# A change to a kernel

A Trainium2 kernel in Tile for eight cores. Each change is traced through the code before it is run; then its result is given, and at the end why.

## The inputs

From the reference program:

~~~python
D_MODEL = 1024
BATCH = 1
SEQ = 512
DEPTH = 1
HEAD_DIM = 64
A_HEADS = 4
A_VDIM = 2 * HEAD_DIM
B_HEADS = 8
B_KV_HEADS = 2
B_GROUP = B_HEADS // B_KV_HEADS
A_OUT = A_HEADS * A_VDIM
B_OUT = B_HEADS * HEAD_DIM
D_MIX = A_OUT + B_OUT
A_QK = A_HEADS * 2 * HEAD_DIM
B_Q = B_HEADS * HEAD_DIM
B_KV = B_KV_HEADS * HEAD_DIM
SPLITS = (A_QK, A_QK, A_OUT, B_Q, B_KV, B_KV)
D_IN_PROJ = sum(SPLITS)
Q_BLOCK = 128
GRID_W = 64
ROPE_THETA = 10000.0
EPS = 1e-6
N_EXPERTS = 32
TOP_K = 4
D_EXPERT = 1024
SWIGLU_LIMIT = 7.0
SWIGLU_ALPHA = 1.702
MOE_BLOCK = 256
kernel_name = "hymba_diffattn_axialgqa_moe_encoder"
_drawn_inputs = setup_float32
def setup_float32(seed: int = 0) -> dict:
    key = jax.random.key(0)
    ks = jax.random.split(key, 24)
    f = jnp.float32
    def nrm(k, shape, scale):
        return jax.random.normal(k, shape, f) * scale
    def gain(k, shape):
        return 1.0 + 0.02 * jax.random.normal(k, shape, f)
    L = DEPTH
    return {
        "x": jax.random.normal(ks[0], (BATCH, SEQ, D_MODEL), f),
        "norm1_g": gain(ks[1], (L, D_MODEL)),
        "w_in": nrm(ks[2], (L, D_MODEL, D_IN_PROJ), D_MODEL ** -0.5),
        "a_qnorm_g": gain(ks[3], (L, HEAD_DIM)),
        "a_knorm_g": gain(ks[4], (L, HEAD_DIM)),
        "a_lq1": nrm(ks[5], (L, HEAD_DIM), 0.1),
        "a_lk1": nrm(ks[6], (L, HEAD_DIM), 0.1),
        "a_lq2": nrm(ks[7], (L, HEAD_DIM), 0.1),
        "a_lk2": nrm(ks[8], (L, HEAD_DIM), 0.1),
        "a_subln_g": gain(ks[9], (L, A_VDIM)),
        "b_qnorm_g": gain(ks[10], (L, HEAD_DIM)),
        "b_knorm_g": gain(ks[11], (L, HEAD_DIM)),
        "w_out": nrm(ks[12], (L, D_MIX, D_MODEL), D_MIX ** -0.5),
        "norm2_g": gain(ks[13], (L, D_MODEL)),
        "router_w": nrm(ks[14], (L, D_MODEL, N_EXPERTS), D_MODEL ** -0.5),
        "router_b": nrm(ks[15], (L, N_EXPERTS), 0.01),
        "w_gate": nrm(ks[16], (L, N_EXPERTS, D_MODEL, D_EXPERT), D_MODEL ** -0.5),
        "b_gate": nrm(ks[17], (L, N_EXPERTS, D_EXPERT), 0.01),
        "w_up": nrm(ks[18], (L, N_EXPERTS, D_MODEL, D_EXPERT), D_MODEL ** -0.5),
        "b_up": nrm(ks[19], (L, N_EXPERTS, D_EXPERT), 0.01),
        "w_down": nrm(ks[20], (L, N_EXPERTS, D_EXPERT, D_MODEL), D_EXPERT ** -0.5),
        "b_down": nrm(ks[21], (L, N_EXPERTS, D_MODEL), 0.01),
    }
def setup_float32(seed=0):
    import zlib
    import numpy as np
    out = dict(_drawn_inputs(seed))
    spreads = {}
    factors = {'a_lq1': 98.944,
     'b_qnorm_g': 8.0,
     'b_knorm_g': 6.511,
     'b_gate': 8.0,
     'b_up': 23.065,
     'b_down': 8.0,
     'a_knorm_g': 3.071,
     'router_b': 2.729}
    for name, (base, spread) in spreads.items():
        noise = np.random.default_rng([zlib.crc32(name.encode()), seed]).standard_normal(out[name].shape)
        drawn = base * np.exp(spread * noise) if base else spread * noise
        out[name] = __import__('jax').numpy.asarray(drawn.astype(out[name].dtype))
    for name, factor in factors.items():
        out[name] = (out[name] * factor).astype(out[name].dtype)
    return out
def setup_inputs():
    return {k: jnp.asarray(v).astype(jnp.bfloat16) for k, v in setup_float32(0).items()}
~~~

## The kernel

This version passes the check below. Parts that the changes do not touch are left out, as marked.

~~~python
import math
import numpy as np
import concourse.bass as bass
import concourse.tile as tile
from concourse import mybir
F32 = mybir.dt.float32
I32 = mybir.dt.int32
F16 = mybir.dt.float16
BF16 = mybir.dt.bfloat16
ALU = mybir.AluOpType
ACTF = mybir.ActivationFunctionType
AX = mybir.AxisListType
E = mybir.EngineType
GROUPS = [list(range(8))]
CAP = 112
PACK = 256
NW = 16
EPS = 1e-6
DEPTH = 4
def input_shard_spec():
    ax = ("core_a", "core_b", "hbm")
    return {
        "w_gate": (None, ax, None, None),
        "w_up": (None, ax, None, None),
        "w_down": (None, ax, None, None),
        "b_gate": (None, ax, None),
        "b_up": (None, ax, None),
    }
# ... lines 29 to 44 left out
def kernel(tc, ins, outs):
    nc = tc.nc
    V, A, T, G, SP = nc.vector, nc.scalar, nc.tensor, nc.gpsimd, nc.sync
# ... lines 48 to 57 left out
    ):
        pp_cm = tc.psum_pool(name="ps", bufs=8)
        psum = {"pool": pp_cm.__enter__()}
        def bank(dt=F32, n=None):
            n = n or (512 if dt == F32 else 1024)
            return psum["pool"].tile([128, n], dt, tag="bank", name="bank")
        c16 = cp.tile([128, 268 + CAP], F16, name="c16")
        id16, upper = c16[:, 0:128], c16[:, 128:256]
        ones_ = cp.tile([128, 128], F16, name="ones_")
        ones16 = ones_[:]
        iota1 = c16[:, 256 : 256 + CAP]
        c32 = cp.tile([128, 256], F32, name="c32")
        id32, fold = c32[:, 0:128], c32[:, 128:256]
        rowp = cp.tile([74, 128], BF16, name="rowp")
        colp = cp.tile([128, 74], F32, name="colp")
        rw = cp.tile([128, 4, 32], BF16, name="rw")
        rw32 = cp.tile([128, 4, 32], F32, name="rw32")
        rb = cp.tile([128, 32], BF16, name="rb")
        xr = cp.tile([128, 512], BF16, name="xr")
        bd = cp.tile([32, 1024], BF16, name="bd")
        lq = cp.tile([1, 4, 64], BF16, name="lq")
        sel = cp.tile([128, 256], F16, name="sel")
        wz = cp.tile([128, 512], BF16, name="wz")
        iota1b = cp.tile([128, CAP], BF16, name="iota1b")
        id16b = cp.tile([128, 128], BF16, name="id16b")
        xb = cp.tile([128, 512], F32, name="xb")
        g_all = cp.tile([128, 4, 32], F16, name="g_all")
        h2_all = cp.tile([128, 4, 2, 512], BF16, name="h2_all")
# ... lines 86 to 97 left out
        def after(d, i):
            tc.add_manual_dep(
                d.ins, i.ins.name, mybir.DependencyInfo(mybir.DependencyClass.Sync, mybir.DependencyReason.DATA), reason="pace",
            )
        def stream(n, gate=None):
            for _ in range(min(n, len(order) - len(issued))):
                name, e, half, (ks, ns) = order[len(issued)]
                if (name, e, half) not in chunk:
                    chunk[name, e, half] = wp.tile([128, 8, 512], BF16, tag="w", name="wchunk")
                t = chunk[name, e, half]
                src = ins[name][0, e].rearrange("(k p) n -> p k n", p=128)[:, :, half * 512 : half * 512 + 512]
                d = SP.dma_start(out=t[:, ks, ns], in_=src[:, ks, ns])
                if len(issued) >= DEPTH:
                    after(d, issued[-DEPTH])
# ... lines 112 to 115 left out
        tick = cp.tile([1, 8], F32, name="tick")
        def sent(i):
            return G.memset(tick[:, i : i + 1], 0.0)
        def warm(n):
            w = bank()
            for _ in range(n):
                T.matmul(w[:], lhsT=id16, rhs=wz[:], start=True, stop=True)
        A.preload_act_table_set("natural_log_exp_and_others")
        if True:
            ap_cm = tc.sbuf_pool(name="attn", bufs=1)
            ap_ = ap_cm.__enter__()
            x_sb = wp.tile([128, 4, 1024], BF16, tag="w", name="x_sb")
            w_sb = wp.tile([128, 8, 448], BF16, tag="w", name="w_sb")
            wout = wp.tile([128, 8, 512], BF16, tag="w", name="wout")
            rope = ap_.tile([128, 2, 4, 2, 32], F32, name="rope")
            gain = ap_.tile([128, 4, 64], BF16, name="gain")
            g1row = ap_.tile([8, 128], BF16, name="g1row")
            xv = x_in.rearrange("(p t) d -> p t d", t=4)
            grow = ap_.tile([1, 4, 64], BF16, name="grow")
            def gain_row(eng, i, n):
                eng.dma_start(out=grow[:, i, :], in_=ins[n][:])
# ... lines 137 to 150 left out
            hd2 = (pid // 2) * 128
            for c0, off, n in (
                (0, o64 + 512, 64),
                (64, grp + 2048, 64),
# ... lines 155 to 158 left out
            ):
                SP.dma_start(out=w_sb[:, :, c0 : c0 + n], in_=wv[:, :, bass.ds(off, n)])
            wov = ins["w_out"][0].rearrange("(k p) n -> p k n", p=128)
            half_d = pid % 2
# ... lines 163 to 176 left out
            w16 = ap_.tile([128, 8, 448], F16, name="w16")
            g1big = ap_.tile([128, 8, 128], BF16, name="g1big")
            qkT = ap_.tile([128, 2, 512], F16, name="qkT")
            va = ap_.tile([128, 4, 192], F16, name="va")
            xT = ap_.tile([128, 8, 512], BF16, name="xT")
            junk = ap_.tile([128, 1024], BF16, name="junk")
            ss1 = ap_.tile([128, 4], F32, name="ss1")
            rx = ap_.tile([128, 4], F32, name="rx")
            epsb = ap_.tile([128, 4], F32, name="epsb")
            V.tensor_copy(out=id16b[:], in_=id16)
            pcol = bank(BF16)
            T.transpose(pcol[:, 0:8], g1row[:], id16b[0:8, 0:8])
            A.copy(g1big[:], pcol[:, 0:8].unsqueeze(2).to_broadcast([128, 8, 128]))
            for t in range(4):
                pt = bank(BF16)
                for k in range(8):
                    T.transpose(pt[:, k * 128 : k * 128 + 128], x_sb[:, t, k * 128 : k * 128 + 128], id16b[:])
                dst, src = xT[:, :, t * 128 : t * 128 + 128], pt[:].rearrange("p (k n) -> p k n", k=8)
                V.tensor_copy(out=dst, in_=src)
                A.activation(junk[:], x_sb[:, t, :], ACTF.Square, accum_out=ss1[:, t : t + 1])
                if t == 1:
                    pgain = bank()
                    T.matmul(pgain[:, 0:256], lhsT=ones_[0:1, :], rhs=grow[:].rearrange("p i f -> p (i f)"), start=True, stop=True)
                    A.copy(gain[:].rearrange("p i f -> p (i f)"), pgain[:, 0:256])
            gq = ap_.tile([128, 4, 64], F32, name="gq")
            gs_ = ap_.tile([128, 4, 64], F32, name="gs_")
            T1 = ap_.tile([128, 2, 4, 2, 64], F32, name="T1")
            T2 = ap_.tile([128, 2, 4, 2, 64], F32, name="T2")
# ... lines 205 to 223 left out
            V.tensor_scalar(out=epsb[:], in0=ss1[:], scalar1=EPS / 1024, scalar2=EPS * EPS, op0=ALU.mult, op1=ALU.add)
            for c0, n in ((256, 128), (384, 64)):
                V.tensor_tensor(out=w16[:, :, c0 : c0 + n], in0=w_sb[:, :, c0 : c0 + n], in1=g1big[:, :, 0:n], op=ALU.mult)
            A.activation(rx[:], ss1[:], ACTF.Ln, scale=1.0 / 1024, bias=EPS)
            A.activation(rx[:], rx[:], ACTF.Exp, scale=-0.5)
            def qk_proj(i):
                ws = slice(128 * i, 128 * i + 128)
                pq = bank()
                for t in range(4):
                    for k in range(8):
                        T.matmul(pq[:, t * 128 : t * 128 + 128], lhsT=xT[:, k, t * 128 : t * 128 + 128], rhs=w16[:, k, ws], start=k == 0, stop=k == 7)
                qk[i] = pq
            def v_proj(t0):
                pv = bank()
                for t in (t0, t0 + 1):
                    for k in range(8):
                        T.matmul(pv[:, (t - t0) * 192 : (t - t0) * 192 + 192], lhsT=xT[:, k, t * 128 : t * 128 + 128], rhs=w16[:, k, 256:448], start=k == 0, stop=k == 7)
                return pv
            def v_out(t0, pv):
                for t in (t0, t0 + 1):
                    A.activation(va[:, t, :], pv[:, (t - t0) * 192 : (t - t0) * 192 + 192], ACTF.Copy, scale=rx[:, t : t + 1])
            def rotate(i):
                pq = qk[i]
                sq = rp.tile([128, 512], F32, name="sq")
                A.activation(sq[:], pq[:], ACTF.Square)
                a = rp.tile([128, 512], F32, name="ra")
                b = rp.tile([128, 512], F32, name="rb_")
# ... lines 251 to 257 left out
                s = rp.tile([128, 8], F32, name="s8")
# ... lines 259 to 266 left out
            def finish_qk(i):
                qk16 = rp.tile([128, 4, 128], F16, name="qk16")
                V.tensor_tensor(
                    out=qk16[:].rearrange("p t (v f) -> p (t v) f", v=2),
                    in0=ra[i][:].rearrange("p (v f) -> p v f", v=8),
                    in1=s8[i][:].unsqueeze(2).to_broadcast([128, 8, 64]),
                    op=ALU.mult,
                )
                pt = bank(F16)
                for t in range(4):
                    T.transpose(pt[:, t * 128 : t * 128 + 128], qk16[:, t, :], id16)
                A.copy(qkT[:, i, :], pt[:, 0:512])
            warm(6)
            qk_proj(0)
# ... lines 281 to 297 left out
            lg_all = cp.tile([128, 4, 2, 33], F32, name="lg_all")
            o_send = cp.tile([128, 4, 2, 192], F16, name="o_send")
            o_recv = cp.tile([128, 8, 192], F16, name="o_recv")
            cc_cm = tc.collective(replica_groups=GROUPS, shared_outs=[o_recv[:], h2_all[:], lg_all[:]], sems=4)
            cc = cc_cm.__enter__()
            def send(cc, i, dst, src, **pattern):
                inc = cc.remote_dma_broadcast_einops(dst, src, remote_sem=cc.sems[i], **pattern)
                cc.wait_inc(cc.sems[i], inc, acquire=[dst])
            units = [(t, br) for t in range(4) for br in range(2)]
            with tc.sbuf_pool(name="sm", bufs=4) as sp_:
                Ps, dens, PTs = {}, {}, {}
                for i in range(len(units) + 3):
                    if i < 8:
                        t, br = units[i]
                        b0 = br * 64
                        s_ps = bank()
                        T.matmul(s_ps[:], lhsT=qkT[b0 : b0 + 64, 1, t * 128 : t * 128 + 128], rhs=qkT[b0 : b0 + 64, 0, :], start=True, stop=True)
                        nm = sp_.tile([128, 1], F32, name="nm")
                        V.tensor_reduce(out=nm[:], in_=s_ps[:], axis=AX.X, op=ALU.max, negate=True)
                        P = sp_.tile([128, 512], F16, name="P")
                        den = sp_.tile([128, 1], F32, name="den")
                        A.activation(P[:], s_ps[:], ACTF.Exp, bias=nm[:], accum_out=den[:])
                        Ps[i], dens[i] = P, den
                    if 0 <= i - 2 < 8:
                        j = i - 2
                        pt = bank(F16)
                        for kt in range(4):
                            T.transpose(pt[:, kt * 128 : kt * 128 + 128], Ps[j][:, kt * 128 : kt * 128 + 128], id16)
                        PT = sp_.tile([128, 512], F16, name="PT")
                        V.tensor_copy(out=PT[:], in_=pt[:, 0:512])
                        V.reciprocal(out=dens[j][:], in_=dens[j][:])
                        PTs[j] = PT
                    if 0 <= i - 3 < 8:
                        j = i - 3
                        t, br = units[j]
                        c0, cn = (0, 128) if br == 0 else (128, 64)
                        o_ps = bank()
                        for kt in range(4):
                            T.matmul(o_ps[:, 0:cn], lhsT=PTs[j][:, kt * 128 : kt * 128 + 128], rhs=va[:, kt, c0 : c0 + cn], start=kt == 0, stop=kt == 3)
                        A.activation(o_send[:, t, :, c0 : c0 + cn], o_ps[:, 0:cn].unsqueeze(1).to_broadcast([128, 2, cn]), ACTF.Copy, scale=dens[j][:])
            send(cc, 0, o_recv[:], o_send[:].rearrange("p t h f -> p (t h) f"), rearrange="R p S f -> S p R f")
            stream(9, sent(0))
# ... lines 340 to 342 left out
            pcol = bank(BF16)
            T.transpose(pcol[:, 0:73], rowp[0:73, :], id16b[0:73, 0:73])
            A.copy(colp[:, 0:73], pcol[:, 0:73])
            V.tensor_scalar(out=colp[:, 32:64], in0=colp[:, 32:64], scalar1=1.0, scalar2=None, op0=ALU.add)
            subg = colp[:, 72:73]
            lp = ap_.tile([128, 2, 64], F32, name="lp")
            ls = ap_.tile([128, 2], F32, name="ls")
            neglam = cp.tile([128, 1], F32, name="neglam")
            plq = bank()
            T.matmul(plq[:, 0:256], lhsT=ones_[0:1, :], rhs=lq[:].rearrange("p i f -> p (i f)"), start=True, stop=True)
            lq_ = ap_.tile([128, 128], F32, name="lq_")
            V.tensor_copy(out=lq_[:], in_=plq[:, 128:256])
# ... lines 355 to 361 left out
            junk = ap_.tile([128, 512], BF16, name="junk2")
            od = ap_.tile([128, 4, 128], F32, name="od")
            oc = ap_.tile([128, 4, 128], F16, name="oc")
            sso = ap_.tile([128, 4], F32, name="sso")
            orv = o_recv[:].rearrange("p (h c) f -> p h c f", c=2)
            V.scalar_tensor_tensor(out=od[:], in0=orv[:, :, 1, 0:128], scalar=neglam[:], in1=orv[:, :, 0, 0:128], op0=ALU.mult, op1=ALU.add)
            ob = ap_.tile([128, 8, 64], F16, name="ob")
            A.copy(ob[:], o_recv[:, :, 128:192])
            for j in range(2):
                A.activation(junk[:, j * 128 : j * 128 + 128], od[:, j, :], ACTF.Square, accum_out=sso[:, j : j + 1])
# ... lines 372 to 374 left out
            oT = ap_.tile([128, 8, 128], F16, name="oT")
# ... lines 376 to 380 left out
            y_ps = bank()
            def out_proj(j, first, last):
                T.matmul(y_ps[:], lhsT=oT[:, j, :], rhs=wout[:, j, :], start=first, stop=last)
            for j in range(4, 8):
                out_proj(j, j == 4, False)
            ptt = bank(F16)
            for j in range(4):
                T.transpose(ptt[:, j * 128 : j * 128 + 128], oc[:, j, :], id16)
            V.tensor_scalar(out=oT[:, 0:4, :], in0=ptt[:, 0:512].rearrange("p (j n) -> p j n", j=4), scalar1=subg, scalar2=None, op0=ALU.mult)
            for j in range(4):
                out_proj(j, False, j == 3)
            x1 = ap_.tile([128, 512], F32, name="x1")
            x1b = ap_.tile([128, 512], BF16, name="x1b")
            lgm = ap_.tile([128, 33], F32, name="lgm")
            xT1 = ap_.tile([128, 4, 128], F32, name="xT1")
            h2v = h2_all[:].rearrange("p t h f -> p (t h) f")
            for q in range(2):
                qs = slice(256 * q, 256 * q + 256)
                V.tensor_add(out=x1[:, qs], in0=y_ps[:, qs], in1=xr[:, qs])
                A.copy(x1b[:, qs], x1[:, qs])
                if q == 0:
                    send(cc, 1, h2v[:, :, qs], x1b[:, qs], repeat="R p f -> S p R f")
# ... lines 403 to 418 left out
        with tc.sbuf_pool(name="moe", bufs=1, reuse_waits="tile") as mp, tc.sbuf_pool(name="moe2", bufs=2, reuse_waits="tile") as mp2:
# ... lines 420 to 425 left out
            gu = [gu_.tile([128, 512], F32, name="gu%d" % i) for i in range(4)]
            def zero(t):
                T.matmul(t[:], lhsT=id16, rhs=wz[:], start=True, stop=True)
            for t in gu:
                zero(t)
            warm(4)
            Sgp = mp.tile([128, 4, 3 * CAP], F16, name="Sgp")
            Sg3 = mp.tile([128, 4, CAP], F16, name="Sg3")
            yT = mp.tile([128, 8, 3 * CAP], BF16, name="yT")
            G.memset(Sgp[:], 0.0)
            G.memset(yT[:], 0.0)
            mine = bass.ds(pid * 4, 4)
            lgs = mp.tile([128, 4, 33], F32, name="lgs")
            lg = mp.tile([128, 4, 32], F32, name="lg")
            r2 = mp.tile([128, 4], F32, name="r2")
            top = mp.tile([128, 4, 8], F32, name="top")
# ... lines 442 to 444 left out
            h2n = mp.tile([128, 4, 2, 512], BF16, name="h2n")
# ... lines 446 to 457 left out
            wu = {k[1:]: v for k, v in chunk.items() if k[0] == "w_up"}
            wd = {k[1:]: v for k, v in chunk.items() if k[0] == "w_down"}
            mask = mp.tile([128, 4, 4], F16, name="mask")
            V.tensor_tensor(out=mask[:], in0=lg[:, :, mine], in1=top[:, :, 3:4].to_broadcast([128, 4, 4]), op=ALU.is_ge)
            rk = bank()
            mv = mask[:].rearrange("p t e -> p (t e)")
            T.matmul(rk[:, 0:16], lhsT=upper, rhs=mv, start=True, stop=False, skip_group_check=True)
            for t in range(4):
                n = 4 - t
                T.matmul(
                    rk[:, 4 * (t + 1) : 20].rearrange("p (t e) -> p t e", e=4),
                    lhsT=ones16,
                    rhs=mask[:, t : t + 1, :].to_broadcast([128, n, 4]),
                    start=False, stop=t == 3, skip_group_check=True,
                )
            rank1 = mp.tile([128, 16], F32, name="rank1")
            rank16 = mp.tile([128, 16], F16, name="rank16")
            gself = mp.tile([128, 16], F32, name="gself")
            cnt = mp.tile([1, 5], I32, name="cnt")
            V.tensor_scalar(out=cnt[:, 0:4], in0=rk[0:1, 16:20], scalar1=1.0, scalar2=float(CAP), op0=ALU.max, op1=ALU.min)
            V.scalar_tensor_tensor(out=rank1[:], in0=rk[:, 0:16], scalar=1.0, in1=mv, op0=ALU.add, op1=ALU.mult)
            tot = mp.tile([128, 4], F32, name="tot")
            V.tensor_copy(out=tot[:], in_=rk[:, 16:20])
            pg1 = [bank(), bank()] + [pa.tile([128, 512], F32, tag="pc%d" % j, name="pc%d" % j) for j in range(2)]
            for t in pg1:
                zero(t)
            spare_n = mp.tile([1, 1], F32, name="spare_n")
            V.tensor_scalar(out=spare_n[:], in0=rk[0:1, 19:20], scalar1=-8.0, scalar2=8.0 * 104, op0=ALU.mult, op1=ALU.add)
            V.tensor_scalar(out=cnt[:, 4:5], in0=spare_n[:], scalar1=1.0, scalar2=512.0, op0=ALU.max, op1=ALU.min)
            shp = [T.shape_register(e) for e in range(5)]
            clamped = "clamped to these bounds by the op that makes it"
            _, counts = nc.values_load_multi_w_load_instructions(
                cnt[0:1, 0:4], engines=(E.PE,), min_val=1, max_val=CAP, skip_runtime_bounds_check_because=clamped,
            )
            T.move_shape(shp[0:4], [[(1, n)] for n in counts])
            S = mp.tile([128, 4, 4, CAP], BF16, name="S")
            for t in range(4):
# ... lines 495 to 497 left out
            ex = mp.tile([128, 4, 32], F32, name="ex")
            em = mp.tile([128, 4, 32], F32, name="em")
            gsum = mp.tile([128, 4], F32, name="gsum")
# ... lines 501 to 510 left out
            offf = mp.tile([128, 2], F32, name="offf")
            off_i = mp.tile([1, 2], I32, name="off_i")
            d2 = mp.tile([128, 1], F32, name="d2")
# ... lines 514 to 518 left out
            def offsets(eng):
                return [0] + [eng.value_load(off_i[0:1, i : i + 1], min_val=0, max_val=(i + 1) * CAP) for i in range(2)]
# ... lines 521 to 526 left out
            selo = mp.tile([128, 256], F16, name="selo")
            blk1 = mp.tile([128, 1], F32, name="blk1")
            G.tensor_copy(out=blk1[:], in_=c16[:, bass.ds(pid + 256 + CAP, 1)])
            first_row = mp.tile([128, 4], F32, name="first_row")
# ... lines 531 to 534 left out
            def residual():
                pgt = bank()
                for t in range(4):
                    T.matmul(pgt[0:32, 0:64], lhsT=g_all[:, t, :], rhs=selo[:, 64 * t : 64 * t + 64], start=t == 0, stop=t == 3)
                gT = mp.tile([32, 64], F16, name="gT")
                A.copy(gT[:], pgt[0:32, 0:64])
                pbd = bank()
                for h in range(2):
                    for t in range(4):
                        T.matmul(pbd[64 * h : 64 * h + 64, :], lhsT=selo[:, 64 * t : 64 * t + 64], rhs=h2_all[:, t, h, :], start=t == 0, stop=False)
                for h in range(2):
                    T.matmul(pbd[64 * h : 64 * h + 64, :], lhsT=gT[:], rhs=bd[:, 512 * h : 512 * h + 512], start=False, stop=True)
                A.copy(xb[:], pbd[:])
            xe = mp.tile([128, 8, 4, CAP], BF16, name="xe")
            for h in range(2):
                pg = pg1 if h else gu
                for t, jj in [(t, jj) for t in range(4) for jj in range(4)] if h == 0 else [(t, jj) for jj in range(4) for t in range(4)]:
                    for e in range(4):
                        T.matmul(
                            pg[jj][:, e * CAP : e * CAP + CAP].shape_from_register(shp[e]),
                            lhsT=h2n[:, t, h, jj * 128 : jj * 128 + 128],
                            rhs=S[:, t, e, :].shape_from_register(shp[e]),
                            start=t == 0 and e == 0, stop=t == 3 and e == 3, skip_group_check=True,
                        )
                for jj in range(4):
                    dst, src = xe[:, 4 * h + jj].rearrange("p e s -> p (e s)"), pg[jj][:, 0 : 4 * CAP]
                    g2 = colp[:, 64 + 4 * h + jj : 65 + 4 * h + jj]
                    if jj % 2:
                        A.activation(dst, src, ACTF.Copy, scale=g2)
                    else:
                        V.tensor_scalar(out=dst, in0=src, scalar1=g2, scalar2=None, op0=ALU.mult)
            most = mp.tile([1, 1], F32, name="most")
            full = mp.tile([1, 5], F32, name="full")
            extra = mp.tile([1, 1], F32, name="extra")
            extra_i = mp.tile([1, 1], I32, name="extra_i")
            V.tensor_reduce(out=most[:], in_=tot[0:1, :], axis=AX.X, op=ALU.max)
            V.tensor_scalar(out=full[:], in0=iota1[0:1, 0:5], scalar1=float(CAP), scalar2=most[:], op0=ALU.mult, op1=ALU.is_lt)
            V.reduce_sum(out=extra[:], in_=full[:], axis=AX.X)
            V.tensor_copy(out=extra_i[:], in_=extra[:])
            ST = mp.tile([128, 3, 4, 128], F16, name="ST")
            mid = mp.tile([128, 4, 8, CAP], BF16, name="mid")
            n4 = 4 * CAP
            turn = [0]
            def next_pair():
                turn[0] ^= 2
                return gu[turn[0]], gu[turn[0] + 1]
            def gate_up(e, b):
                glu(e, b, *gate_up_mm(e, b))
            def bank4(ps):
                return ps[:, 0 : 4 * CAP].rearrange("p (j s) -> p j s", j=4)
            def gate_up_mm(e, b, fill=False):
                pgate, pup = next_pair()
                for ps, w in ((pgate, wg[e, b]), (pup, wu[e, b])):
                    for k in range(8):
                        for j in range(4):
                            T.matmul(
                                ps[:, j * CAP : j * CAP + CAP].shape_from_register(shp[e]),
                                lhsT=w[:, k, j * 128 : j * 128 + 128],
                                rhs=xe[:, k, e, :].shape_from_register(shp[e]),
                                start=k == 0 and j == 0, stop=k == 7 and j == 3, skip_group_check=True,
                            )
                        if fill and k % 2 == 1:
                            w_ = bank()
                            T.matmul(w_[:].shape_from_register(shp[4]), lhsT=id16b[:], rhs=wz[:].shape_from_register(shp[4]), start=True, stop=True)
                return pgate, pup
            def glu(e, b, pgate, pup):
                c0 = e * 8 + b * 4
                gb = mp2.tile([128, 4, CAP], BF16, name="gb")
                ub = mp2.tile([128, 4, CAP], BF16, name="ub")
                sg = mp2.tile([128, 4, CAP], BF16, name="sg")
                def bias(c):
                    return colp[:, c : c + 4].unsqueeze(2).to_broadcast([128, 4, CAP])
                V.tensor_tensor(out=gb[:], in0=bank4(pgate), in1=bias(c0), op=ALU.add)
                V.tensor_scalar(out=gb[:], in0=gb[:], scalar1=7.0, scalar2=None, op0=ALU.min)
                A.activation(sg[:], gb[:], ACTF.Sigmoid, scale=1.702)
                if (e, b) == (3, 1):
                    V.tensor_tensor(out=gb[:], in0=gb[:], in1=sg[:], op=ALU.mult)
                V.tensor_tensor(out=ub[:], in0=bank4(pup), in1=bias(32 + c0), op=ALU.add)
                V.tensor_scalar(out=ub[:], in0=ub[:], scalar1=8.0, scalar2=-6.0, op0=ALU.min, op1=ALU.max)
                if (e, b) != (3, 1):
                    V.tensor_tensor(out=gb[:], in0=gb[:], in1=sg[:], op=ALU.mult)
                V.tensor_tensor(out=mid[:, e, 4 * b : 4 * b + 4, :], in0=ub[:], in1=gb[:], op=ALU.mult)
            def back(i):
                n = 128 if i < 2 else CAP
                pst = bank(F16)
                for t in range(4):
                    src = Sgp[:, t, 128 * i : 128 * i + 128] if i < 2 else Sg3[:, t, :]
                    T.transpose(pst[0:n, t * 128 : t * 128 + 128], src, id16)
                A.copy(ST[0:n, i].rearrange("p t m -> p (t m)"), pst[0:n, 0:512])
            fin = mp.tile([128, 512], BF16, name="fin")
            ov = out.rearrange("(R r) d -> r R d", r=64)
            y = mp.tile([128, 3, 1024], BF16, name="y")
            def down_t(e):
                for half_, ps in enumerate(next_pair()):
                    w = wd[e, half_]
                    for j in range(4):
                        for k in range(8):
                            T.matmul(
                                ps[:, j * CAP : j * CAP + CAP].shape_from_register(shp[e]),
                                lhsT=w[:, k, j * 128 : j * 128 + 128],
                                rhs=mid[:, e, k, :].shape_from_register(shp[e]),
                                start=k == 0, stop=k == 7,
                            )
                    A.copy(yT[:, 4 * half_ : 4 * half_ + 4, bass.ds(off_a[e], CAP)], bank4(ps))
            def down_last(e):
                pair_ = next_pair()
                for ks in (range(4), range(4, 8)):
                    for half_, ps in enumerate(pair_):
                        for k in ks:
                            for j in range(4):
                                T.matmul(
                                    ps[:, j * CAP : j * CAP + CAP].shape_from_register(shp[e]),
                                    lhsT=wd[e, half_][:, k, j * 128 : j * 128 + 128],
                                    rhs=mid[:, e, k, :].shape_from_register(shp[e]),
                                    start=k == 0 and j == 0, stop=k == 7 and j == 3, skip_group_check=True,
                                )
                        if ks[-1] == 7:
                            A.copy(yT[:, 4 * half_ : 4 * half_ + 4, bass.ds(off_a[e], CAP)], bank4(ps))
            def turn_back(h, banks):
                for i, pt in enumerate(banks):
                    for j in range(4):
                        T.transpose(pt[:, j * 128 : j * 128 + 128], yT[:, 4 * h + j, 128 * i : 128 * i + 128], id16b[:])
                    dst = y[:, i, 512 * h : 512 * h + 512]
                    if i:
                        V.tensor_copy(out=dst, in_=pt[:, 0:512])
                    else:
                        A.copy(dst, pt[:, 0:512])
            def down(n0, n, py, ks):
                w, c0 = wd[3, n0 // 512], n0 % 512
                for k in ks:
                    T.matmul(py[0:CAP, 0:n], lhsT=mid[:, 3, k, :], rhs=w[:, k, c0 : c0 + n], start=k == 0, stop=k == 7)
            def down_out(n0, n, py):
                A.copy(y[0:CAP, 2, n0 : n0 + n], py[0:CAP, 0:n])
            def pair(pool):
                return [pool.tile([128, 512], F32, tag="pc%d" % j, name="pc%d" % j) for j in range(2)]
            def combine(pc, i, q, start, stop, n=128):
                for t in range(4):
                    T.matmul(
                        pc[t // 2][:, 256 * (t % 2) : 256 * (t % 2) + 256], lhsT=ST[0:n, i, t], rhs=y[0:n, i, 256 * q : 256 * q + 256],
                        start=start and t % 2 == 0, stop=stop and t % 2 == 1, skip_group_check=True,
                    )
            chunks = [(256 * i, 256) for i in range(4)]
            part_ = wp.tile([128, 4096], BF16, tag="w", name="part")
            part = [part_[:, 4 * n0 : 4 * n0 + 4 * n].rearrange("p (t f) -> p t f", t=4) for n0, n in chunks]
            acc = wp.tile([128, 4, 2, 512], BF16, tag="w", name="acc")
            def half(q, j):
                return acc[:, q, j]
            def early(q, pc):
                for i in range(2):
                    combine(pc, i, q, i == 0, i == 1)
                A.copy(half(q, 0), pc[0][:])
                V.tensor_copy(out=half(q, 1), in_=pc[1][:])
            def preload(q, pc):
                T.matmul(pc[0][:], lhsT=id16b[:], rhs=half(q, 0), start=True, stop=False, skip_group_check=True)
            def finish(i, pc):
                n0, n = chunks[i]
                c0 = n0 % 256
                for t in (2, 3, 0, 1):
                    T.matmul(
                        pc[t // 2][:, 256 * (t % 2) + c0 : 256 * (t % 2) + c0 + n], lhsT=ST[0:CAP, 2, t], rhs=y[0:CAP, 2, n0 : n0 + n],
                        start=i < 3 and t == 2, stop=t % 2 == 1, skip_group_check=True,
                    )
                for j in (1, 0):
                    dst, src = part[i][:, 2 * j : 2 * j + 2, :], pc[j][:].rearrange("p (t f) -> p t f", t=2)[:, :, c0 : c0 + n]
                    if i < 3 and j:
                        V.tensor_add(out=dst, in0=src, in1=half(i, 1).rearrange("p (t f) -> p t f", t=2))
                    elif j:
                        V.tensor_copy(out=dst, in_=src)
                    else:
                        A.copy(dst, src)
                send(cc, i, recv[i], part[i], rearrange="R (S a) t f -> S (R a) t f", sizes={"a": 16, "t": 4})
            def deliver(i):
                n0, n = chunks[i]
                h, c0 = n0 // 512, n0 % 512
                hs, cs = slice(64 * h, 64 * h + 64), slice(c0, c0 + n)
                pr = bank() if i < 2 else gu[p1 + i - 2]
                for t in range(4):
                    T.matmul(pr[hs, 0:n], lhsT=sel[:, 64 * t : 64 * t + 64], rhs=recv[i][:, t, :], start=t == 0, stop=t == 3)
                V.tensor_add(out=fin[hs, cs], in0=pr[hs, 0:n], in1=xb[hs, cs])
                q0 = c0 // 256 * 256
                quarter = fin_all[hs, 8 * q0 : 8 * q0 + 2048].rearrange("p (R f) -> p R f", R=8)
                send(cc, 4 + i, quarter[:, :, c0 - q0 : c0 - q0 + n], fin[hs, cs], repeat="R p f -> S p R f")
                if (n0 + n) % 256 == 0:
                    SP.dma_start(out=ov[:, :, n0 + n - 256 : n0 + n], in_=quarter)
            def again(e):
                e1 = bass.ds(e, 1)
                S0, Sg0 = S[:, :, 0, :], Sg3[:]
                xs, bg, bu, gb = y[0:CAP, 0, :], mid[0:CAP, 1].rearrange("p k s -> p (k s)")[:, 0:512], mid[0:CAP, 2].rearrange("p k s -> p (k s)")[:, 0:512], yT[0:CAP, 0:2, :].rearrange("p k s -> p (k s)")[:, 0:512]
                sg, ub = y[0:CAP, 1, 0:512], y[0:CAP, 1, 512:1024]
                r4 = rank16[:].rearrange("p (t e) -> p t e", e=4)[:, :, e1]
                V.tensor_tensor(out=S0, in0=iota1.unsqueeze(1).to_broadcast([128, 4, CAP]), in1=r4.to_broadcast([128, 4, CAP]), op=ALU.is_equal)
                V.tensor_tensor(out=Sg0, in0=S0, in1=g_all[:, :, bass.ds(pid * 4 + e, 1)].to_broadcast([128, 4, CAP]), op=ALU.mult)
                def load(i, name, b):
                    SP.dma_start(out=spare[i][:], in_=ins[name][0][e1, :, 512 * b : 512 * b + 512].rearrange("o (k p) n -> p (o k) n", p=128))
                def flip(src, dst):
                    pt = bank(BF16)
                    for k in range(8):
                        T.transpose(pt[:, k * CAP : k * CAP + CAP], src[:, 128 * k : 128 * k + 128], id16b[0:CAP, 0:CAP])
                    V.tensor_copy(out=dst, in_=pt[:, 0 : 8 * CAP].rearrange("p (k s) -> p k s", k=8))
                for h in range(2):
                    for t in range(4):
                        T.matmul(spare_ps[h][0:CAP, :], lhsT=S[:, t, 0, :], rhs=h2n[:, t, h, :], start=t == 0, stop=t == 3)
                    V.tensor_copy(out=xs[:, 512 * h : 512 * h + 512], in_=spare_ps[h][0:CAP, :])
                flip(xs, xe[:, :, 0, :])
                V.tensor_tensor(out=xe[:, :, 0, :], in0=xe[:, :, 0, :], in1=colp[:, 64:72].unsqueeze(2).to_broadcast([128, 8, CAP]), op=ALU.mult)
                for b in range(2):
                    load(0, "w_gate", b)
                    load(1, "w_up", b)
                    SP.dma_start(out=bg, in_=ins["b_gate"][0][e1, 512 * b : 512 * b + 512].rearrange("o n -> (o n)").partition_broadcast(CAP))
                    SP.dma_start(out=bu, in_=ins["b_up"][0][e1, 512 * b : 512 * b + 512].rearrange("o n -> (o n)").partition_broadcast(CAP))
                    for i in range(2):
                        for k in range(8):
                            T.matmul(spare_ps[i][0:CAP, :], lhsT=xe[:, k, 0, :], rhs=spare[i][:, k, :], start=k == 0, stop=k == 7)
                    V.tensor_tensor(out=gb, in0=spare_ps[0][0:CAP, :], in1=bg, op=ALU.add)
                    V.tensor_scalar(out=gb, in0=gb, scalar1=7.0, scalar2=None, op0=ALU.min)
                    A.activation(sg, gb, ACTF.Sigmoid, scale=1.702)
                    V.tensor_tensor(out=gb, in0=gb, in1=sg, op=ALU.mult)
                    V.tensor_tensor(out=ub, in0=spare_ps[1][0:CAP, :], in1=bu, op=ALU.add)
                    V.tensor_scalar(out=ub, in0=ub, scalar1=7.0, scalar2=-7.0, op0=ALU.min, op1=ALU.max)
                    V.scalar_tensor_tensor(out=xs[:, 512 * b : 512 * b + 512], in0=ub, scalar=1.0, in1=gb, op0=ALU.add, op1=ALU.mult)
                flip(xs, mid[:, 0])
                for b in range(2):
                    load(b, "w_down", b)
                    for k in range(8):
                        T.matmul(spare_ps[b][0:CAP, :], lhsT=mid[:, 0, k, :], rhs=spare[b][:, k, :], start=k == 0, stop=k == 7)
                    V.tensor_copy(out=xs[:, 512 * b : 512 * b + 512], in_=spare_ps[b][0:CAP, :])
                pst = bank(F16)
                for t in range(4):
                    T.transpose(pst[0:CAP, t * 128 : t * 128 + 128], Sg3[:, t, :], id16)
                V.tensor_copy(out=ST[0:CAP, 0].rearrange("p t m -> p (t m)"), in_=pst[0:CAP, 0:512])
                for q in range(3):
                    combine(spare_ps, 0, q, True, True, CAP)
                    for j in range(2):
                        V.tensor_add(out=half(q, j), in0=half(q, j), in1=spare_ps[j][:])
                combine(last, 0, 3, False, False, CAP)
            gate_up(0, 0)
            rounds = nc.values_load(extra_i[0:1, 0:1], min_val=0, max_val=5)
            gate_up(0, 1)
            _, (n,) = nc.values_load_multi_w_load_instructions(
                cnt[0:1, 4:5], engines=(E.PE,), min_val=1, max_val=512, skip_runtime_bounds_check_because=clamped,
            )
            T.move_shape(shp[4:5], [[(1, n)]])
            off_a = offsets(A)
            gate_up(1, 0)
            down_t(0)
            gate_up(1, 1)
            back(0)
            gate_up(2, 0)
            back(1)
            down_t(1)
            gate_up(2, 1)
            residual()
            back(2)
            down_last(2)
            turn_back(0, [bank(BF16), bank(BF16)])
            turn_back(1, [t[:].bitcast(BF16) for t in gu[turn[0] ^ 2 : (turn[0] ^ 2) + 2]])
            early(0, [bank(), bank()])
            early(1, pair(pa))
            early(2, [bank(), bank()])
            last = pair(pa)
            for i in range(2):
                combine(last, i, 3, i == 0, False)
            gate_up(3, 0)
            p0, p1 = turn[0], turn[0] ^ 2
            banks1 = gate_up_mm(3, 1, True)
            spare = [wp.tile([128, 8, 512], BF16, tag="w", name="spare") for _ in range(2)]
            spare_ps = gu[p0 : p0 + 2]
            with tc.If(rounds == 0, preferred_fallthrough_block=False) as few:
                pass
            with few.Else():
                r2 = rank16[:].rearrange("p (t e) -> p t e", e=4)[:, :, 2:3]
                V.tensor_scalar(out=r2, in0=r2, scalar1=d2[:], scalar2=None, op0=ALU.add)
                with tc.For_i(0, rounds, 1):
                    V.tensor_scalar(out=rank16[:], in0=rank16[:], scalar1=-float(CAP), scalar2=None, op0=ALU.add)
                    with tc.For_i(0, 4, 1) as e:
                        again(e)
            pcs = [gu[p0 : p0 + 2], gu[p1 : p1 + 2]]
            recv_ = wp.tile([128, 4096], BF16, tag="w", name="recv")
            recv = [recv_[:, 4 * n0 : 4 * n0 + 4 * n].rearrange("p (t f) -> p t f", t=4) for n0, n in chunks]
            fin_all = wp.tile([128, 4096], BF16, tag="w", name="fin_all")
            cc_cm = tc.collective(replica_groups=GROUPS, shared_outs=[recv_[:], fin_all[:]], sems=8)
            cc = cc_cm.__enter__()
            glu(3, 1, *banks1)
            preload(0, pcs[0])
            preload(1, pcs[1])
            py = [None] * 4
            def down_part(i, ks):
                if ks[0] == 0:
                    py[i] = bank()
                down(*chunks[i], py[i], ks)
                if ks[-1] == 7:
                    down_out(*chunks[i], py[i])
            every, first, second = range(8), range(4), range(4, 8)
            down_part(0, first)
            down_part(1, first)
            down_part(0, second)
            down_part(1, second)
            finish(0, pcs[0])
            down_part(2, first)
            finish(1, pcs[1])
            preload(2, pcs[0])
            down_part(2, second)
            down_part(3, first)
            finish(2, pcs[0])
            down_part(3, second)
            deliver(0)
            finish(3, last)
            for i in range(1, 4):
                deliver(i)
                if i < 2:
                    warm(2)
            cc_cm.__exit__(None, None, None)
            gu_cm.__exit__(None, None, None)
            pa_cm.__exit__(None, None, None)
            pm_cm.__exit__(None, None, None)
~~~

## The check

Each version is built for the chip and then run in the instruction-level simulator with its race detector on. The run must end, and the outputs must be finite and agree with the reference within bounds. A version can fail by a data race, a semaphore race, a deadlock, NaN or inf, wrong values, a read of memory that it has not written, or a refusal by the build. The simulator fills memory that was never written with NaN and refuses most reads of bytes that still belong to an earlier tile. Tile gives a tile its slot at its first write; tiles of one tag take their slots in the order in which the code first writes them, while other ready work may be reordered; a deadlock over slots is found when the kernel is built. The race detector takes semaphore waits and drains, with what follows from them, as order. Queue order serves between TensorE's matmuls and transposes, except in the row-tile case below; on another engine it does not order a compute instruction's write after an earlier compute instruction's read, whatever the distance. It also counts as data races, when nothing orders them, two engines on one PSUM bank and 32-partition quadrant, reads included; two matmuls from different row tiles of one tiling mode into one bank and quadrant; and two Pool instructions in which different Q7 cores both read or both write the same 16 partitions, the cores being counted from each operand's start partition. A wait on an engine's compute instruction covers its earlier compute instructions. Most reads of SBUF or PSUM bytes last written under another tensor's name are refused, padding included.

## Change 1, to the kernel above

~~~diff
--- before.py
+++ after.py
@@ -659,12 +659,6 @@
                         V.tensor_copy(out=dst, in_=pt[:, 0:512])
                     else:
                         A.copy(dst, pt[:, 0:512])
-            def down(n0, n, py, ks):
-                w, c0 = wd[3, n0 // 512], n0 % 512
-                for k in ks:
-                    T.matmul(py[0:CAP, 0:n], lhsT=mid[:, 3, k, :], rhs=w[:, k, c0 : c0 + n], start=k == 0, stop=k == 7)
-            def down_out(n0, n, py):
-                A.copy(y[0:CAP, 2, n0 : n0 + n], py[0:CAP, 0:n])
             def pair(pool):
                 return [pool.tile([128, 512], F32, tag="pc%d" % j, name="pc%d" % j) for j in range(2)]
             def combine(pc, i, q, start, stop, n=128):
@@ -694,6 +688,9 @@
                         pc[t // 2][:, 256 * (t % 2) + c0 : 256 * (t % 2) + c0 + n], lhsT=ST[0:CAP, 2, t], rhs=y[0:CAP, 2, n0 : n0 + n],
                         start=i < 3 and t == 2, stop=t % 2 == 1, skip_group_check=True,
                     )
+            def finish_out(i, pc):
+                n0, n = chunks[i]
+                c0 = n0 % 256
                 for j in (1, 0):
                     dst, src = part[i][:, 2 * j : 2 * j + 2, :], pc[j][:].rearrange("p (t f) -> p t f", t=2)[:, :, c0 : c0 + n]
                     if i < 3 and j:
@@ -817,28 +814,59 @@
             glu(3, 1, *banks1)
             preload(0, pcs[0])
             preload(1, pcs[1])
-            py = [None] * 4
-            def down_part(i, ks):
-                if ks[0] == 0:
-                    py[i] = bank()
-                down(*chunks[i], py[i], ks)
+            py = [bank()]
+            zero(py[0])
+            pt = bank(BF16)
+            def down_t3(i, ks):
+                w, c0 = wd[3, chunks[i][0] // 512], chunks[i][0] % 512
+                r0 = 2 * CAP * (i % 2)
+                for k in ks:
+                    for j in range(2):
+                        T.matmul(
+                            py[-1][:, r0 + j * CAP : r0 + j * CAP + CAP].shape_from_register(shp[3]),
+                            lhsT=w[:, k, c0 + 128 * j : c0 + 128 * j + 128],
+                            rhs=mid[:, 3, k, :].shape_from_register(shp[3]),
+                            start=i == 2 and k == 0 and j == 0, stop=k == 7, skip_group_check=True,
+                        )
                 if ks[-1] == 7:
-                    down_out(*chunks[i], py[i])
-            every, first, second = range(8), range(4), range(4, 8)
-            down_part(0, first)
-            down_part(1, first)
-            down_part(0, second)
-            down_part(1, second)
+                    A.copy(yT[:, 2 * i : 2 * i + 2, 0:CAP], py[-1][:, r0 : r0 + 2 * CAP].rearrange("p (j s) -> p j s", j=2))
+            def turn3(i):
+                for j in range(2):
+                    T.transpose(pt[0:CAP, 256 * i + 128 * j : 256 * i + 128 * j + 128], yT[:, 2 * i + j, 0:CAP], id16b[:])
+            def turned(i):
+                V.tensor_copy(out=y[0:CAP, 2, 256 * i : 256 * i + 256], in_=pt[0:CAP, 256 * i : 256 * i + 256])
+            def down_3(ks):
+                for k in ks:
+                    T.matmul(
+                        py[-1][0:CAP, 2 * CAP : 2 * CAP + 256], lhsT=mid[:, 3, k, :], rhs=wd[3, 1][:, k, 256:512],
+                        start=False, stop=k == 7, skip_group_check=True,
+                    )
+            first, second = range(4), range(4, 8)
+            down_t3(0, first)
+            down_t3(1, first)
+            down_t3(0, second)
+            turn3(0)
+            turned(0)
+            down_t3(1, second)
             finish(0, pcs[0])
-            down_part(2, first)
+            turn3(1)
+            finish_out(0, pcs[0])
+            turned(1)
+            down_t3(2, first)
+            down_t3(2, second)
             finish(1, pcs[1])
             preload(2, pcs[0])
-            down_part(2, second)
-            down_part(3, first)
+            turn3(2)
+            finish_out(1, pcs[1])
+            turned(2)
+            down_3(first)
             finish(2, pcs[0])
-            down_part(3, second)
+            finish_out(2, pcs[0])
+            down_3(second)
+            A.copy(y[0:CAP, 2, 768:1024], py[-1][0:CAP, 2 * CAP : 2 * CAP + 256])
             deliver(0)
             finish(3, last)
+            finish_out(3, last)
             for i in range(1, 4):
                 deliver(i)
                 if i < 2:
~~~

### Trace

1. The diff, hunk by hunk.
- `down` and `down_out` go: they made y rows directly in a bank and copied them with A.
- `finish` is split. The combining matmuls stay, while the copies to `part[i]` and `send` move to `finish_out`.
- `py = [bank()]` is zeroed, and `pt = bank(BF16)` is taken beside it.
- `down_t3` writes py columns r0..r0+223 with `shp[3]`, then A copies to `yT[:, 2i:2i+2, 0:CAP]`.
- `turn3` transposes yT into pt, and `turned` copies pt to `y[0:CAP, 2]` on V.
- `down_3` makes the last quarter directly, in py columns 224..479.
- The tail sequence is rewritten around these.

2. Names. Is any removed name still used? `down_part`, `every`, `down` and `down_out` have no remaining printed caller; `first` and `second` are redefined. `finish_out` sets its own `n0`, `n`, `c0`. The `pt` inside `turn_back`, `flip` and `back` is local to each function, so the new outer `pt` captures nothing.

3. Shapes of `down_t3`. For i=0: `wd[3,0]`, c0=0, r0=0. For i=1: `wd[3,0]`, c0=256, r0=224. For i=2: `chunks[2][0]`=512, so `wd[3,1]`, c0=0, r0=0. With j=0,1 the weight columns are 0..127 and 128..255 of the quarter, matching yT blocks 2i and 2i+1. The furthest column reached by i=1 is 224+224=448. The furthest of `down_3` is 224+256=480, below 512. Weight column, yT block and `y` column 256i+128j agree.

4. First accumulation, i=0 and i=1. `start` is False throughout, so what lies underneath? `zero(py[0])` is a start matmul over all 512 columns and 128 partitions, leaving zeros with bits set. The Trainium skill's PSUM page states that a matmul without `first_mm` adds where the bit is set, hence 0 plus the product. Order i=0 k 0..3, i=1 k 0..3, i=0 k 4..7, i=1 k 4..7 contains no start, so neither open group clears the other. Each slot receives eight terms in its first n columns; columns n..111 remain zero.

5. The start at i=2. Here `start=i == 2 and k == 0 and j == 0` clears bits over the bank on all four quadrants, because M=128. Is i=1 still open or unread? Its k=7 was issued earlier in `down_t3(1, second)`, and its A.copy stands before `down_t3(2, first)`. Data are untouched by a clear in any case. For i=2, j=0 k=0 overwrites; j=1 k=0 finds bits clear and overwrites; k=1..7 add. Columns n..111 of each slot keep the zeros they already had, since i=0 used the same n. The copied 224 columns are therefore finite and right.

6. `down_3` has `start=False` at k=0. Does it add onto i=1's values in columns 224..447? The i=2 start cleared those bits on every quadrant, and i=2 then sets bits only inside columns 0..223. So k=0 overwrites 224..479 on partitions 0..111, setting bits, and k=1..7 accumulate across `first` and `second`. TensorE matmuls finish in program order, and both groups wait for the same A read of that bank. The interleaved `finish(2, ...)` writes only gu banks. Sum correct.

7. Bank conflicts. py is written by T and read by A; pt is written by T and read by V. After `A.copy` of i=0, `down_t3(1, second)` writes the same bank. These are accesses of one tile by two engines, which Tile serialises by bank, not by column. The same tracking covers `turn3(1)` after `turned(0)`, and `down_3(first)` after the i=2 copy. Row tiles: contraction is 128 for all of them, so no second row tile enters either bank. Nothing remains unordered here.

8. Transposes. `turn3` takes yT [128,112] with `id16b[:]` into `pt[0:CAP, 128 columns]`, BF16 to BF16. Runs of 128 elements start at even columns, so every 2-byte pair is an aligned word. Columns end at 256·2+256=768, within 1024. A transpose clears bits but not earlier data, and V has program-earlier reads anyway. V reading bf16 from PSUM is legal; each instruction has one PSUM input.

9. yT reuse. `turn_back` read columns 0..255 earlier, and `again` may write it as scratch on V. The new A.copy writes columns 0..111 of blocks 0..5 before `turn3` reads exactly those. The write after T's reads and V's writes is an ordinary dependency on the same tile, so a semaphore is generated. `y[0:CAP, 2]` is written for 0..255, 256..511, 512..767 by `turned` and 768..1023 by A.copy, each before `finish` 0, 1, 2, 3 reads that range. No unwritten byte is read.

10. Values of unused rows. Formerly slots past n held a bias-driven value; now they are zeros in the first three quarters. `ST[:, 2]` comes from Sg3, which holds no token in an unused slot, so either gives nothing. Rounding is fp32 to bf16 once, the transpose moves it unchanged.

11. Slots of tag "bank". gu holds four banks and pa's pc0/pc1 two, which leaves two if pa has one buffer each; the pool lines are left out. py and pt are two. Does any other `bank()` come while both live? `glu`, `preload`, `finish` and `finish_out` take none. The next is `deliver(0)`, after the last `turned(2)` and after the last A.copy of py, so both can be released without waiting on it. The removed code also held two. No cycle forms.

12. `finish`/`finish_out` split. `preload(2, pcs[0])` starts pcs[0][0] after `finish_out(0)` has been traced, and `finish(2)` restarts pcs[0][1] likewise. `finish_out(1)` reads pcs[1], which is next written by `deliver(2)` through `gu[p1]`. Sends run 0, 1, 2, then deliver's 4, then 3, 5, 6, 7, the old order, each on its own semaphore. Receive regions are unchanged.

13. `shp[3]` after the If. It is set by `T.move_shape(shp[0:4], ...)`, and no printed line writes it again; the new use lies beyond the conditional and loops. `again` uses plain shapes. How the register allocation spans the branch is not stated by the Trainium skill, so this remains a small residual risk.

14. Weighing. No certain fault was found. The riskiest access is `down_3` with no start over columns that i=1 had filled; it closes with `start=i == 2 and k == 0 and j == 0`, whose zero region is the full bank. The forecast is that the version passes.

Verdict before the run: it passes the check (chance of passing: 83 in 100).

### Result

The version passed the check.

## Why change 1 passed

A near version read memory that it had not written, or went out of bounds:

~~~text
concourse.bass_interp.WorkerFailure: Worker process crashed during simulation: 1 (exit code 1), 2 (exit code 1), 3 (exit code 1), 4 (exit code 1), 5 (exit code 1), 6 (exit code 1), 7 (exit code 1), 8 (exit code 1)
Worker 1 raised RuntimeError: Attempt to read data for psum tensor bank_2336 (id: 87) accessed memory that's potentially conflicting with
- bank_2285 (line 63, id: 85)
(The other workers' errors are in this exception's `raised`, and on stderr.)
~~~

From that version to this one:

~~~diff
--- before.py
+++ after.py
@@ -853,5 +853,4 @@
             finish_out(0, pcs[0])
             turned(1)
-            py.append(bank())
             down_t3(2, first)
             down_t3(2, second)
~~~

`A.copy` in `down_t3` reads two whole 112-column slots of `py[-1]`, 224 columns, while the matmuls write only the first n columns of each, n coming from `shp[3]`. Columns n to 111 of each slot need another writer. `zero(py[0])` is that writer: it covers all 512 columns, and since `py` holds one bank, `down_t3(2, ...)` works in it too. Its `start` clears `has_written` bits over the bank but not data, as the Trainium skill's PSUM page states, so the unused columns stay zero.

The near version had `py.append(bank())` before `down_t3(2, first)`. `py[-1]` was then a fresh tile with no `zero`, and only n columns per slot were written before the copy of 224. The message refuses a read of `bank_2336` that conflicts with `bank_2285`. Likely the first is the appended bank and the second an earlier tile in its slot, possibly `py[0]`; the message names neither the instruction nor the tiles in the code. The deciding rule is the checker's refusal of bytes that still belong to an earlier tile, given in the check's text and shown by the message. A full-width read after a register-shaped write needs an initialisation under that tile's own name.

On a chip. No chip run of this version is shown, and a pass in the simulator leaves that open.

The trace in hindsight. The forecast was right. Step 5 decided it: columns n to 111 "keep the zeros they already had", in the same zeroed bank, exactly what the near version lost. Step 14 instead named `down_3` as riskiest, although step 5 had already closed the exposed read. Step 2 is false in one detail: `back` has no `pt`, its bank is named `pst`; nothing hangs on it. Step 10's "bias-driven value" is too narrow: the gate and up matmuls are shaped by `shp[e]` too, so past n the `gu` banks may also hold what earlier matmuls left, to which the bias was added; the step's conclusion does not depend on it. Steps 4, 10 and 11 rest partly on left-out lines: the filling of `wz`, the making of `Sg3`, and the gu and pa pools. The result settles the doubt over the slots and, for the simulator and the path that ran, the one over `shp[3]` after the branch.

To carry over. When a matmul writes a register-shaped number of columns and a later copy reads the full slot, check that this very tile, not an earlier one of its tag, was filled over the whole range first. A clear of `has_written` bits leaves such a fill intact.
